# A change to a kernel

A Trainium2 kernel in raw Bass for eight cores. Each change is traced through the code before it is run; then its result is given, and at the end why.

## The inputs

From the reference program:

~~~python
D_MODEL = 1024
BATCH = 1
SEQ = 16384
DEPTH = 1
W_A = 3 * D_MODEL // 2
CONV_K = 3
CHUNK = 128
DH_B = 128
H_B = D_MODEL // DH_B
W_B = H_B * DH_B
D_FF = 4 * D_MODEL
N_PROJ = 3 * W_A + 2 * W_B + 2 * D_MODEL
LN_EPS = 1e-5
ALPHA = (2.0 * DEPTH) ** 0.25
BETA = (8.0 * DEPTH) ** -0.25
OFF_BA = 0
OFF_CA = OFF_BA + W_A
OFF_HA = OFF_CA + W_A
OFF_UB = OFF_HA + W_A
OFF_VB = OFF_UB + W_B
OFF_GA = OFF_VB + W_B
OFF_GB = OFF_GA + D_MODEL
kernel_name = "hybrid_shortconv_gmlp_deepnorm_encoder"
def setup_inputs(seed: int = 0) -> dict:
    key = jax.random.key(seed)
    ks = jax.random.split(key, 20)
    L = DEPTH
    def nrm(k, shape, scale):
        return jax.random.normal(k, shape, jnp.float32) * scale
    return {
        "x": nrm(ks[0], (BATCH, SEQ, D_MODEL), 1.0),
        "w_in": nrm(ks[1], (L, D_MODEL, N_PROJ), D_MODEL ** -0.5),
        "b_gate": nrm(ks[2], (L, 2 * D_MODEL), 0.02),
        "conv_w": nrm(ks[3], (L, CONV_K, W_A), CONV_K ** -0.5),
        "v_norm_g": 1.0 + nrm(ks[4], (L, W_B), 0.02),
        "v_norm_b": nrm(ks[5], (L, W_B), 0.02),
        "w_s": nrm(ks[6], (L, H_B, CHUNK, CHUNK), CHUNK ** -0.5),
        "b_s": 1.0 + nrm(ks[7], (L, H_B, CHUNK), 0.02),
        "w_pa": nrm(ks[8], (L, W_A, D_MODEL), W_A ** -0.5),
        "w_pb": nrm(ks[9], (L, W_B, D_MODEL), W_B ** -0.5),
        "w_o": nrm(ks[10], (L, D_MODEL, D_MODEL), BETA * D_MODEL ** -0.5),
        "ln1_g": 1.0 + nrm(ks[11], (L, D_MODEL), 0.02),
        "ln1_b": nrm(ks[12], (L, D_MODEL), 0.02),
        "w_ff1": nrm(ks[13], (L, D_MODEL, D_FF), BETA * D_MODEL ** -0.5),
        "w_ff2": nrm(ks[14], (L, D_FF, D_MODEL), BETA * D_FF ** -0.5),
        "ln2_g": 1.0 + nrm(ks[15], (L, D_MODEL), 0.02),
        "ln2_b": nrm(ks[16], (L, D_MODEL), 0.02),
    }
~~~

## The kernel

This version passes the check below. Parts that the changes do not touch are left out, as marked.

~~~python
import numpy as np
import concourse.bass as bass
import concourse.mybir as mybir
from concourse.bass_utils import run_bass_kernel_spmd
from contextlib import ExitStack
F32 = mybir.dt.float32
BF16 = mybir.dt.bfloat16
AF = mybir.ActivationFunctionType
ALU = mybir.AluOpType
NCORES = 8
D = 1024
SEQ = 16384
TOK = SEQ // NCORES
T = 1024
ST = TOK // T
W_A = 1536
D_FF = 4096
OFF_BA, OFF_CA, OFF_HA, OFF_UB, OFF_VB, OFF_GA, OFF_GB = 0, 1536, 3072, 4608, 5632, 6656, 7680
LN_EPS = 1e-5
ALPHA = float(2.0 ** 0.25)
NS = 8
TW = 1040
TH = T + 2
THIRD = TH // 3
N_WARM = 10
CV_CW0, CV_CW1, CV_CW2, CV_BGA, CV_BGB, CV_VG, CV_VB = 0, 12, 24, 36, 44, 52, 60
NCV = 84
PIECES = tuple((k, 1) for k in range(8))
W_PIECES = (tuple((k, 1) for k in range(8)), ((0, 1), (1, 1), (2, 1), (3, 1), (4, 2), (6, 2)))
F2_ORDER = ("M5", "M3", "M2", "M6", "M4", "M1", "M7")
F2_PLAIN = {"M2": 0, "M5": 1}
F2_PLACE = {"M3": 0, "M4": 1, "M1": 2, "M6": 3, "M7": 4}
F2_BY_CHUNK = ("M5", "M3", "M2", "M6", "M4")
def weight_blocks():
    blocks = []
    def add(name, k0, nk, cols):
        blocks.append((name, k0, nk, cols))
        return len(blocks) - 1
    p = {"A": [None] * 6, "U": [None] * 4, "YZ": [], "F1": [], "F2": []}
    def add_a(g):
        ch = ((OFF_CA + g * 256, 256), (OFF_HA + g * 256, 256))
        lo = add("w_in", 0, 4, ch)
        hi = add("w_in", 4, 4, ch)
        p["A"][g] = (lo, hi, add("w_in", 0, 8, ((OFF_BA + g * 256, 256),)))
    def add_u(g):
        p["U"][g] = add("w_in", 0, 8, ((OFF_UB + g * 256, 256),))
    for g in range(5):
        add_a(g)
    add_u(0)
    add_u(1)
    add_a(5)
    add_u(2)
    add_u(3)
    for g in range(4):
        c = ((g * 256, 256),)
        p["YZ"].append((
            add("w_pa", 0, 6, c),
            add("w_pa", 6, 6, c),
            add("w_in", 0, 8, ((OFF_GA + g * 256, 256),)),
            add("w_pb", 0, 8, c),
            add("w_in", 0, 8, ((OFF_GB + g * 256, 256),)),
        ))
    p["F1"] = [add("w_ff1", 0, 8, ((g * 256, 256),)) for g in range(16)]
    p["F2"] = [[add("w2q" if m in F2_PLAIN else "scratch", q * 4, 4, ((0, 512),)) for q in range(4)] for m in F2_ORDER]
    return blocks, p
W_BLOCKS, W_PLAN = weight_blocks()
NBLK = len(W_BLOCKS)
NWB = W_PLAN["F2"][0][0]
BY_SP = [name == "scratch" for name, _, _, _ in W_BLOCKS]
OPENED = (0, 1, 3, 4)
def third_no(st, ca, i):
    return (24 if st else 0) + (ca - (0 if st else 4)) * 3 + i
def ab_no(st, ca, half):
    return (st * 12 + ca) * 2 + half
def y_no(st, oc, name, half):
    at = ("ya", "ga", "yb", "gb").index(name)
    return st * 64 + oc * 8 + (half * 4 + at if oc == 7 else at * 2 + half)
def gate_no(st, oc, name, half):
    at = ("ga", "gb").index(name)
    return st * 32 + oc * 4 + (half * 2 + at if oc == 7 else at * 2 + half)
def f1_no(st, fc, half):
    return st * 64 + (half * 16 + fc if fc < 16 else 32 + (fc - 16) * 2 + half)
V_SLOTS = {(5, 0): 0, (5, 2): 1, (6, 0): 2, (6, 1): 3, (6, 2): 4, (7, 0): 5, (7, 1): 6, (7, 2): 7}
V_AT = {tt: at for at, tt in V_SLOTS.items()}
def side_bank(st, at):
    ca, slot = at
    return 2 * ((third_no(st, ca, 2) + 1) % 2) if slot == 2 else 4
def side_steps(st, ca, slot):
    if st and 1 <= ca <= 4 and slot == 2:
        yield "tail", ca - 1, 0
    if (ca, slot) in V_SLOTS:
        yield "v", V_SLOTS[ca, slot], 0
    if st == 0 and (ca, slot) == (6, 3):
        yield "cc", 0, 0
    if (ca, slot) == (7, 3):
        yield "wide", 1, 0
    if ca >= 8:
        yield "su", 2 * (ca - 8) + slot // 2, slot % 2
def a_steps(st):
    for ca in range(0 if st else 4, 12):
        for i in range(3):
            yield "third", ca, i
            if i:
                yield from side_steps(st, ca, i - 1)
        yield "conv", ca, 0
        yield from side_steps(st, ca, 2)
        for half in range(2):
            yield "b", ca, half
        yield from side_steps(st, ca, 3)
Y_ORDER = [(name, half) for name in ("ya", "ga", "yb", "gb") for half in range(2)]
Y_ORDER_END = [(name, half) for half in range(2) for name in ("ya", "ga", "yb", "gb")]
def y_steps():
    for oc in range(8):
        for name, half in (Y_ORDER_END if oc == 7 else Y_ORDER):
            yield oc, name, half
O_EARLY = ((), (("mid", 0),), (("xbf", 0), ("mid", 1)), (("xbf", 1), ("mid", 2)), (("xbf", 2), ("mid", 3)),
           (("xbf", 3),), (("mid", 4),), (("xbf", 4), ("mid", 5)))
O_LATE = {0: (("xbf", 5), ("mid", 6)), 3: (("xbf", 6), ("mid", 7)), 6: (("xbf", 7),)}
def f1_steps():
    for half in range(2):
        for fc in range(16):
            yield fc, half
    for fc in range(16, 32):
        for half in range(2):
            yield fc, half
F2_BANK = {"M5": 0, "M3": 4, "M2": 0, "M6": 4, "M4": 0, "M1": 4, "M7": 4}
F2_INTO = {
    "M5": ((0, 1, 1, True), (0, 0, -1, True)),
    "M3": ((0, 1, 1, False),),
    "M2": ((1, 0, 1, True), (1, 1, -1, True)),
    "M6": ((1, 1, 1, False),),
    "M4": ((1, 0, 1, False), (0, 0, 1, False)),
    "M1": ((1, 1, 1, False),),
    "M7": ((0, 0, 1, False),),
}
N_INTO = 4 * sum(len(v) for v in F2_INTO.values())
def into_done(st, m, t):
    n = st * N_INTO
    for other in F2_ORDER[:F2_ORDER.index(m)]:
        n += 4 * len(F2_INTO[other])
    if st == ST - 1 and (m == "M7" or (m, t) == ("M1", 3)):
        n += 1
    return n + (t + 1) * len(F2_INTO[m])
def m_no(st, m, t):
    return st * 28 + F2_ORDER.index(m) * 4 + t
PRE_A = {5: 0, 7: 1, 9: 2, 11: 3}
PRE_Y = {1: 4, 2: 5, 3: 6, 4: 7, 5: 8, 6: 9}
PRE_F = {9: 10, 17: 11, 25: 12, 33: 13, 41: 14, 49: 15}
N_EARLY = 10
def pre_buffer(k):
    if k % 2:
        return 1, k // 2
    return (0, k // 2) if k < N_EARLY else (2, (k - N_EARLY) // 2)
AFF_AT = {12 + 3 * tt: tt for tt in range(8)}
def agg_no(st, tt):
    return st * 8 + (tt - 4 if tt >= 4 else tt + 4)
END_DVE = (5, 7, 1, 2, 3)
END_POOL = (4, 6, 0)
END_ACT = (4, 5, 6, 7, 1, 0, 2, 3)
O_FIRST = (2, 3, 0, 1, 4, 5, 6, 7)
O_SECOND = (2, 3, 4, 5, 6, 7, 0, 1)
O_BANKS = (3, 4, 5, 0, 3, 4, 6, 7)
O_HALO_BANKS = (2, 2, 1, 2)
SCALE_AT = {0: 1, 1: 2, 3: 3, 2: 4}
def block_uses():
    uses = {}
    for g, (lo, hi, b) in enumerate(W_PLAN["A"]):
        uses[lo] = uses[hi] = ("ch", g, 0)
        uses[b] = ("b", g, 0)
    for g, u in enumerate(W_PLAN["U"]):
        uses[u] = ("u", g, 0)
    for g, ids in enumerate(W_PLAN["YZ"]):
        for i, name in zip(ids, ("ya", "ya", "ga", "yb", "gb")):
            uses[i] = (name, g, 0)
    for g, i in enumerate(W_PLAN["F1"]):
        uses[i] = ("f1", g, 0)
    for n, ids in enumerate(W_PLAN["F2"]):
        for q, i in enumerate(ids):
            uses[i] = ("f2", n, q)
    return uses
USES = block_uses()
def build_program():
    nc = bass.Bass("TRN2", target_bir_lowering=False)
    x_d = nc.dram_tensor("x", [TOK, D], F32, kind="ExternalInput").ap()
    xh_d = nc.dram_tensor("xhT", [128, ST * 16], F32, kind="ExternalInput").ap()
    xT_d = nc.dram_tensor("xT", [ST * 1024, T], F32, kind="ExternalInput").ap()
    w0_d = nc.dram_tensor("wfirst", [2 * 1024, 512], F32, kind="ExternalInput").ap()
    wb_d = nc.dram_tensor("wblk", [NWB * 128, 2048], F32, kind="ExternalInput").ap()
    w2_d = nc.dram_tensor("w2q", [16 * 128, 2048], F32, kind="ExternalInput").ap()
    sc_d = nc.dram_tensor("scratch", [5 * 4 * 128, 2048], BF16, kind="Internal").ap()
    wg_d = nc.dram_tensor("wbig", [2 * 128, 8192], F32, kind="ExternalInput").ap()
    cv_d = nc.dram_tensor("colvecs", [128, NCV], F32, kind="ExternalInput").ap()
    wsT_d = nc.dram_tensor("wsT", [128, 1024], F32, kind="ExternalInput").ap()
    bs_d = nc.dram_tensor("bsrow", [1, 1024], F32, kind="ExternalInput").ap()
    g2_d = nc.dram_tensor("ln2g", [1, 1024], F32, kind="ExternalInput").ap()
    b2_d = nc.dram_tensor("ln2b", [1, 1024], F32, kind="ExternalInput").ap()
    g1_d = nc.dram_tensor("ln1g", [1, 1024], F32, kind="ExternalInput").ap()
    b1_d = nc.dram_tensor("ln1b", [1, 1024], F32, kind="ExternalInput").ap()
    y_d = nc.dram_tensor("y", [TOK, D], F32, kind="ExternalOutput").ap()
    with ExitStack() as es:
        def sb(name, shape, dt):
            return es.enter_context(nc.sbuf_tensor(name, shape, dt))
        def sem(name):
            return es.enter_context(nc.semaphore(name))
        def sems(name, n):
            return [sem(f"{name}{i}") for i in range(n)]
        regP = sb("regP", [128, 32768], BF16)
        regQ = sb("regQ", [128, 8192], F32)
        regR = sb("regR", [128, 8, TW], BF16)
        ring = sb("ring", [128, NS, 2048], BF16)
        bigW = sb("bigW", [128, 8, 1024], BF16)
        t4 = [sb(f"t4_{i}", [128, 1032], F32) for i in range(5)]
        t2 = [sb(f"t2_{i}", [128, 512], F32) for i in range(4)]
# ... lines 214 to 217 left out
        ones = sb("ones", [128, 128], F32)
        xhf = sb("xhf", [128, ST * 16], F32)
        hy = sb("hy", [128, 4, 4], F32)
        colv = sb("colv", [128, NCV], F32)
# ... lines 222 to 226 left out
        ps = es.enter_context(nc.psum_tensor("ps", [128, 8, 512], F32))
# ... lines 228 to 268 left out
        a_neg, a_sq, a_relu, a_root, a_u = sem("a_neg"), sem("a_sq"), sem("a_relu"), sem("a_root"), sem("a_u")
# ... lines 270 to 277 left out
        def landed(i):
            return 16 * sum(1 for j in range(i % NS, i + 1, NS) if j not in OPENED and BY_SP[j % NBLK] == BY_SP[i % NBLK])
        def block(st, b):
            i = st * NBLK + b
            nk, ncol = W_BLOCKS[b][2], sum(n for _, n in W_BLOCKS[b][3])
            return ring[:, i % NS, 0:nk * ncol].rearrange("p (k n) -> p k n", k=nk)
# ... lines 284 to 299 left out
        with nc.Block() as block_:
            @block_.tensor
            def _(e):
                def group(bank, pairs, done=None, n=512, o=0):
                    for k, (l, r) in enumerate(pairs):
                        i = e.matmul(ps[:, bank, o:o + n], lhsT=l, rhs=r, start=k == 0, stop=k == len(pairs) - 1)
                    if done is not None:
                        i.then_inc(done, 1)
                def slot_ready(st, b):
                    i = st * NBLK + b
                    if i not in OPENED:
                        e.wait_ge((l_fslot if BY_SP[b] else l_slot)[i % NS], landed(i))
                def opening():
                    first = [[ring[:, 3 * s + i, :].rearrange("p (k n) -> p k n", k=4) for i in range(2)] for s in range(2)]
                    def part(s, gi, kc, start, stop):
                        j, half, kind = gi // 4, gi // 2 % 2, gi % 2
                        return e.matmul(ps[:, gi, :], lhsT=first[s][kc // 4][:, kc % 4, kind * 256 + j * 128:kind * 256 + (j + 1) * 128],
                                        rhs=xT[:, kc, half * 512:(half + 1) * 512], start=start, stop=stop)
                    def halo(ca, n):
                        kind, kc, j = n // 8, n % 8, ca % 2
                        return e.matmul(ps[:, O_HALO_BANKS[ca], 2 * kind:2 * kind + 2],
                                        lhsT=first[ca // 2][kc // 4][:, kc % 4, kind * 256 + j * 128:kind * 256 + (j + 1) * 128],
                                        rhs=xT[:, kc, T:TH], start=kc == 0, stop=kc == 7)
# ... lines 323 to 387 left out
                    for k in range(8):
                        ca, half, bank = k // 2, k % 2, O_BANKS[k]
                        WB = block(0, W_PLAN["A"][ca // 2][2])
# ... lines 391 to 413 left out
                def stage_a(st):
                    for kind, a, b in a_steps(st):
                        if kind == "third":
# ... lines 417 to 429 left out
                            for p in range(2):
                                if t in (0, 1):
                                    e.wait_ge(*((d_a, 4), (a_hy, 3), (a_hy, 4), (d_a, 5))[2 * t + p])
                                elif t in (24, 25):
                                    e.wait_ge(d_f2, into_done(0, "M4", bank + p))
                                elif i == 0 and ca - 1 in (5, 6, 7):
                                    e.wait_ge(a_gv, st * 8 + V_SLOTS[ca - 1, 2] + 1)
                                elif i == 0 and ca - 1 >= 8:
                                    e.wait_ge((d_m, a_gu)[p], st * 16 + 4 * (ca - 1 - 8) + 3)
                                else:
                                    e.wait_ge((a_c, d_ch)[p], t - 1)
                                group(bank + p, [((lo if kc < 4 else hi)[:, kc % 4, p * 256 + j * 128:p * 256 + (j + 1) * 128], xT[:, kc, i * THIRD:(i + 1) * THIRD]) for kc in range(8)],
                                      pe_ch, THIRD)
                        elif kind == "b":
                            ca, half = a, b
                            ib = W_PLAN["A"][ca // 2][2]
                            W = block(st, ib)
                            if ca % 2 == 0 and half == 0:
                                slot_ready(st, ib)
                            if st and ca == 0:
                                e.wait_ge(d_f2, into_done(0, "M7", 2 + half))
                            else:
                                e.wait_ge(d_a, ab_no(st, ca, half) - 1)
                            group(6 + half, [(W[:, kc, (ca % 2) * 128:(ca % 2 + 1) * 128], xT[:, kc, half * 512:(half + 1) * 512]) for kc in range(8)], pe_b)
                        elif kind == "v":
                            tt = a
                            ts = slice(tt * 128, (tt + 1) * 128)
                            bank = side_bank(st, V_AT[tt])
                            if V_AT[tt][1] == 2:
                                e.wait_ge(a_c, third_no(st, V_AT[tt][0], 2))
                                e.wait_ge(d_ch, third_no(st, V_AT[tt][0], 2))
                            elif tt == 0:
                                e.wait_ge(l_wide, 32 * st + 16)
                                if st:
                                    e.wait_ge(d_f2, into_done(0, "M7", 1))
                                else:
                                    e.wait_ge(d_a, 6)
                            elif st == 0 and tt == 5:
                                e.wait_ge(d_cc, 8)
                            else:
                                e.wait_ge(a_gv, st * 8 + tt)
                            for kc in range(8):
                                for c in range(2):
                                    i = e.matmul(ps[:, bank + c, :], lhsT=xT[:, kc, ts], rhs=bigW[:, kc, c * 512:(c + 1) * 512], start=kc == 0, stop=kc == 7)
                            i.then_inc(pe_v, 1)
                        elif kind == "cc":
                            e.wait_ge(p_mem, 3)
                            e.wait_ge(l_wsf, 16)
                            e.wait_ge(a_gv, 5)
                            for h in range(8):
                                i = e.matmul(ps[:, 4 + h // 4, (h % 4) * 128:(h % 4 + 1) * 128], lhsT=ones[:], rhs=wsf[:, h * 128:(h + 1) * 128], start=True, stop=True)
                            i.then_inc(pe_cc, 1)
                        elif kind == "su":
                            h, half = a, b
                            n = st * 16 + h * 2 + half
                            U = block(st, W_PLAN["U"][h // 2])
                            at = (8 + h // 2, h % 2 * 2 + half)
                            bank = side_bank(st, at)
                            if (h, half) == (0, 0):
                                e.wait_ge(l_ws, 16)
                                e.wait_ge(a_gv, st * 8 + 8)
                            elif at[1] == 2:
                                e.wait_ge(a_c, third_no(st, at[0], 2))
                                e.wait_ge(d_ch, third_no(st, at[0], 2))
                            else:
                                e.wait_ge(d_m, n - (at[1] == 3))
                            if h == 0:
                                e.wait_ge(a_vn, st * 8 + half * 4 + 4)
                            for c in range(4):
                                i = e.matmul(ps[:, bank, c * 128:(c + 1) * 128], lhsT=vn_sb[:, half * 4 + c, h * 128:(h + 1) * 128], rhs=wsTb[:, h, :], start=True, stop=True)
                            i.then_inc(pe_s, 1)
                            if h % 2 == 0 and half == 0:
                                slot_ready(st, W_PLAN["U"][h // 2])
                            if (h, half) != (0, 0) and at[1] != 2:
                                e.wait_ge(a_gu, n - (at[1] == 3))
                            group(bank + 1, [(U[:, kc, (h % 2) * 128:(h % 2 + 1) * 128], xT[:, kc, half * 512:(half + 1) * 512]) for kc in range(8)], pe_u)
                def stage_y(st):
                    for oc, name, half in y_steps():
                        ids = W_PLAN["YZ"][oc // 2]
                        js = slice((oc % 2) * 128, (oc % 2 + 1) * 128)
                        hs = slice(half * 512, (half + 1) * 512)
                        bank = 2 * ("ya", "ga", "yb", "gb").index(name) + half
                        fresh = oc % 2 == 0 and half == 0
                        if name == "ya":
                            if oc == 0:
                                e.wait_ge(d_a, ab_no(st, 11, half) + 1)
                                e.wait_ge((d_m, a_gu)[half], st * 16 + 15)
                            else:
                                e.wait_ge(d_gate, gate_no(st, oc - 1, "ga", half) + 1)
                            if fresh:
                                slot_ready(st, ids[0])
                                slot_ready(st, ids[1])
                            p0, p1 = block(st, ids[0]), block(st, ids[1])
                            group(bank, [((p0 if k < 6 else p1)[:, k % 6, js], a_sb[:, k, hs]) for k in range(12)], pe_y)
                        elif name == "yb":
                            if oc == 0:
                                e.wait_ge(d_bb, st * 16 + 15 + half)
                                e.wait_ge(*((d_m, st * 16 + 16), (a_gu, st * 16 + 16))[half])
                            else:
                                e.wait_ge(d_gate, gate_no(st, oc - 1, "gb", half) + 1)
                            if fresh:
                                slot_ready(st, ids[3])
                            W = block(st, ids[3])
                            group(bank, [(W[:, k, js], bb_sb[:, k, hs]) for k in range(8)], pe_y)
                        else:
                            if oc == 0 and name == "ga":
                                e.wait_ge(*((a_c, third_no(st, 11, 2) + 1), (d_ch, third_no(st, 11, 2) + 1))[half])
                            elif oc == 0:
                                e.wait_ge(d_a, ab_no(st, 11, half) + 1)
                            else:
                                e.wait_ge(a_sig, gate_no(st, oc - 1, name, half) + 1)
                            ig = ids[2 if name == "ga" else 4]
                            if fresh:
                                slot_ready(st, ig)
                            W = block(st, ig)
                            group(bank, [(W[:, k, js], xT[:, k, hs]) for k in range(8)], pe_y)
                def stage_o(st):
                    e.wait_ge(l_wide, 32 * st + 32)
                    for tt in range(8):
                        ts = slice(tt * 128, (tt + 1) * 128)
                        bank = 2 * (tt % 4)
                        if tt % 4 == 0:
                            e.wait_ge(d_z, st * 16 + 15 + tt // 4)
                        if tt in (0, 2):
                            e.wait_ge(d_gate, gate_no(st, 7, ("ga", "gb")[tt // 2], 1) + 1)
                        elif tt in (1, 3):
                            e.wait_ge(a_sig, gate_no(st, 7, ("ga", "gb")[tt // 2], 1) + 1)
                        else:
                            e.wait_ge(d_o, st * 8 + tt - 3)
                        for kc in range(8):
                            for c in range(2):
                                i = e.matmul(ps[:, bank + c, :], lhsT=z_sb[:, kc, ts], rhs=bigW[:, kc, c * 512:(c + 1) * 512], start=kc == 0, stop=kc == 7)
                        i.then_inc(pe_o, 1)
                def stage_f1(st):
                    for fc, half in f1_steps():
                        n = f1_no(0, fc, half)
                        ib = W_PLAN["F1"][fc // 2]
                        W = block(st, ib)
                        if fc == 0:
                            for tt in range(half * 4, half * 4 + 4):
                                e.wait_ge(l_x1T[tt], 16 * st + 16)
                        if fc % 2 == 0 and half == 0:
                            slot_ready(st, ib)
                        if n < 8:
                            e.wait_ge(d_o, st * 8 + 4 + n // 2 + 1)
                        else:
                            e.wait_ge(a_relu, st * 64 + n - 7)
                        group(n % 8, [(W[:, kc, (fc % 2) * 128:(fc % 2 + 1) * 128], x1T[:, kc, half * 512:(half + 1) * 512]) for kc in range(8)], pe_f1)
                def stage_f2(st):
                    for g, m in enumerate(F2_ORDER):
                        left = {"M5": xs, "M3": hid[:, 0:16, 0:512], "M2": xs, "M6": hid[:, 0:16, 512:1024],
                                "M4": hid[:, 16:32, 512:1024], "M1": hid[:, 0:16, 0:512], "M7": hid[:, 16:32, 0:512]}[m]
                        onto = m in ("M6", "M7")
                        def operands_ready(q):
                            slot_ready(st, W_PLAN["F2"][g][q])
                            if m in ("M5", "M2", "M6"):
                                e.wait_ge(d_x, st * 20 + {"M5": 0, "M2": 4, "M6": 8}[m] + q + 1)
                            elif q == 0 and m == "M3":
                                e.wait_ge(d_hid, st * 64 + 64)
                            elif q == 0 and m in ("M1", "M7"):
                                e.wait_ge(d_x, st * 20 + {"M7": 16, "M1": 20}[m])
                        def bank_ready(t):
                            if m in ("M5", "M3"):
                                e.wait_ge(a_relu, st * 64 + 56 + F2_BANK[m] + t + 1)
                            else:
                                e.wait_ge(d_f2, into_done(st, {"M2": "M5", "M6": "M3", "M4": "M2", "M1": "M6", "M7": "M1"}[m], t))
                        def product(q, t, k, bank, c=0, n=512):
                            W = block(st, W_PLAN["F2"][g][q])
                            return e.matmul(ps[:, bank, 0:n], lhsT=left[:, 4 * q + k, t * 128:(t + 1) * 128], rhs=W[:, k, c:c + n],
                                            start=q == 0 and k == 0 and not onto, stop=q == 3 and k == 3, skip_group_check=onto)
                        if m in F2_BY_CHUNK:
                            for q in range(4):
                                operands_ready(q)
                                for t in range(4):
                                    if q == 0:
                                        bank_ready(t)
                                    for k in range(4):
                                        i = product(q, t, k, F2_BANK[m] + t)
                                    if q == 3:
                                        i.then_inc(pe_f2, 1)
                                if q < 3:
                                    i.then_inc(pe_fq, 1)
                            continue
                        for t in range(4):
                            bank_ready(t)
                            split = st == ST - 1 and t == 3
                            if split and m == "M1":
                                e.wait_ge(d_f2, into_done(st, "M4", 3))
                            for c, n, bank in ((0, 256, 3), (256, 256, 7)) if split else ((0, 512, F2_BANK[m] + t),):
                                for q in range(4):
                                    if t == 0:
                                        operands_ready(q)
                                    for k in range(4):
                                        i = product(q, t, k, bank, c, n)
                                    if t == 3 and q < 3 and (c or not split):
                                        i.then_inc(pe_fq, 1)
                                if m == "M7" or not split or c:
                                    i.then_inc(pe_f2, 1)
                opening()
                for st in range(ST):
                    stage_a(st)
                    stage_y(st)
                    stage_o(st)
                    stage_f1(st)
                    stage_f2(st)
            @block_.scalar
            def _(e):
                def scale(ca, hc, cv):
                    e.activation(out=cv[:, 0:1024], in_=hc[:, 1:1025], func=AF.Identity, scale=colv[:, CV_CW1 + ca:CV_CW1 + ca + 1]).then_inc(a_scale, 1)
                def edge(hc):
                    e.activation(out=hc[:, 0:1], in_=hc[:, 1026:1027], func=AF.Copy).then_inc(a_edge, 1)
                def place_halo(st):
                    e.activation(out=xT[:, :, T:TH], in_=xhf[:, st * 16:(st + 1) * 16].rearrange("p (k n) -> p k n", k=8), func=AF.Copy).then_inc(a_xh, 1)
                def opening():
                    e.wait_ge(d_zero, 1)
                    e.activation(out=junk2[:], in_=regP[:, 0:8], func=AF.Copy)
                    for i in range(2):
                        e.wait_ge(l_sw[i], 16)
                        e.activation(out=ring[:, 0, i * 512:i * 512 + 256], in_=sw[:, i * 512:i * 512 + 256], func=AF.Copy).then_inc(a_cast, 1)
                    e.wait_ge(l_xh, 16)
                    place_halo(0)
                    for s in range(2):
                        for gi in (0, 2, 4, 6):
                            j, half = gi // 4, gi // 2 % 2
                            e.wait_ge((pe_o1, pe_o2)[s], gi + 1)
                            e.activation(out=hcs[2 * s + j][:, 1 + half * 512:513 + half * 512], in_=ps[:, gi, :], func=AF.Copy).then_inc(a_spill, 1)
                    e.wait_ge(l_cv, 16)
                    def halo_copy(ca):
                        e.wait_ge(pe_oh, ca + 1)
                        e.activation(out=hy[:, ca, :], in_=ps[:, O_HALO_BANKS[ca], 0:4], func=AF.Copy).then_inc(a_hy, 1)
                    def opened_edge(ca):
                        e.wait_ge(d_halo, ca + 1)
                        edge(hcs[ca])
                    e.wait_ge(p_mul, 2)
                    scale(0, hcs[0], cvs[0])
                    e.wait_ge(p_mul, 4)
                    scale(1, hcs[1], cvs[1])
                    halo_copy(0)
                    opened_edge(0)
                    halo_copy(1)
                    opened_edge(1)
                    e.wait_ge(p_mul, 7)
                    scale(3, hcs[3], cvs[3])
                    halo_copy(2)
                    opened_edge(2)
                    e.wait_ge(p_mul, 8)
                    scale(2, hcs[2], cvs[2])
                    halo_copy(3)
                    opened_edge(3)
                def norm(st, tt):
                    e.wait_ge(p_v, 3 * (st * 8 + tt) + 3)
                    e.activation(out=vn_sb[:, tt, :], in_=rq[tt], func=AF.Identity, scale=stat[tt][:, 15:16], bias=stat[tt][:, 21:22]).then_inc(a_vn, 1)
                def stage_a(st):
                    for kind, a, b in a_steps(st):
                        if kind == "third":
                            ca, i = a, b
                            t = third_no(st, ca, i)
                            hc = t4[ca % 2]
                            e.wait_ge(pe_ch, 2 * t + 1)
                            if i == 0:
                                e.wait_ge(d_tap, 2 * (st * 12 + ca) - (6 if (st, ca) in ((0, 4), (0, 5)) else 2))
                            e.activation(out=hc[:, 1 + i * THIRD:1 + (i + 1) * THIRD], in_=ps[:, 2 * (t % 2), 0:THIRD], func=AF.Copy).then_inc(a_c, 1)
                        elif kind == "conv":
                            ca = a
                            e.wait_ge(d_ch, third_no(st, ca, 2) + 1)
                            edge(t4[ca % 2])
                            if st and ca == 0:
                                e.wait_ge(d_aff, 8)
                            elif (st, ca) == (0, 4):
                                e.wait_ge(d_tap, 2 * 2 + 2)
                            elif (st, ca) == (0, 5):
                                e.wait_ge(d_tap, 2 * 3 + 2)
                            elif st and ca == 1:
                                e.wait_ge(d_a, ab_no(0, 11, 1) + 1)
                            else:
                                e.wait_ge(d_a, ab_no(st, ca - 2, 1) + 1)
                            scale(ca, t4[ca % 2], t4[2 + ca % 2])
                        elif kind == "v":
                            tt = a
                            e.wait_ge(pe_v, st * 8 + tt + 1)
                            if st:
                                e.wait_ge(l_y[tt], 16)
                            elif tt < 4:
                                e.wait_ge(p_mul, 8)
                            elif tt < 6:
                                e.wait_ge(d_a, 8)
                            else:
                                e.wait_ge(d_cc, 8)
                            e.activation(out=rq[tt].rearrange("p (a b) -> p a b", a=2), in_=ps[:, side_bank(st, V_AT[tt]):side_bank(st, V_AT[tt]) + 2, :], func=AF.Gelu_apprx_tanh).then_inc(a_gv, 1)
                            if tt:
                                norm(st, tt - 1)
                        elif kind == "su":
                            h, half = a, b
                            n = st * 16 + h * 2 + half
                            if n == st * 16:
                                norm(st, 7)
                            e.wait_ge(pe_u, n + 1)
                            if n % 16 >= 2:
                                e.wait_ge(d_bb, n - 1)
                            elif st:
                                e.wait_ge(d_hid, 64)
                            e.activation(out=t2[2 * (n % 2)][:], in_=ps[:, side_bank(st, (8 + h // 2, h % 2 * 2 + half)) + 1, :], func=AF.Gelu_apprx_tanh).then_inc(a_gu, 1)
                def stage_y(st):
                    for oc, name, half in y_steps():
                        if name in ("ya", "yb"):
                            continue
                        at = ("ga", "gb").index(name)
                        bank = 2 + 4 * at + half
                        e.wait_ge(pe_y, y_no(st, oc, name, half) + 1)
                        if oc == 0:
                            e.wait_ge(d_bb, st * 16 + 16)
                        else:
                            e.wait_ge(d_z, st * 16 + (oc - 1) * 2 + half + 1)
                        e.activation(out=t2[2 * at + half][:], in_=ps[:, bank, :], func=AF.Sigmoid,
                                     bias=colv[:, (CV_BGA, CV_BGB)[at] + oc:(CV_BGA, CV_BGB)[at] + oc + 1]).then_inc(a_sig, 1)
                def stage_o(st):
                    if st == 0:
                        e.wait_ge(l_sc[0], 32 * 5)
                    for tt in range(8):
                        e.wait_ge(d_o, st * 8 + tt + 1)
                        e.activation(out=st1[tt][:, 1:2], in_=st1[tt][:, 0:1], func=AF.Copy, scale=-1.0 / D).then_inc(a_neg, 1)
                        e.wait_ge(a_neg, st * 8 + tt + 1)
                        e.activation(out=junk, in_=rq[tt], func=AF.Square, bias=st1[tt][:, 1:2], accum_out=st1[tt][:, 2:3]).then_inc(a_sq, 1)
                def stage_f1(st):
                    for fc, half in f1_steps():
                        n = f1_no(st, fc, half)
                        e.wait_ge(pe_f1, n + 1)
                        if n % 64 < 4:
                            e.wait_ge(d_z, st * 16 + 16)
                        else:
                            e.wait_ge(d_hid, n - 3)
                        e.activation(out=t2[n % 4][:], in_=ps[:, n % 8, :], func=AF.Relu).then_inc(a_relu, 1)
                opening()
                for st in range(ST):
                    stage_a(st)
                    stage_y(st)
                    stage_o(st)
                    stage_f1(st)
                    if st + 1 < ST:
                        place_halo(st + 1)
                    else:
                        for tt in END_ACT:
                            if tt in END_POOL:
                                e.wait_ge(p_m, END_POOL.index(tt) + 1)
                                e.activation(out=rq[tt], in_=rq[tt], func=AF.Identity, scale=st2[tt][:, 21:22], bias=st2[tt][:, 22:23]).then_inc(a_u, 1)
                            else:
                                e.wait_ge(d_agg, agg_no(st, tt) + 1)
                                e.activation(out=st2[tt][:, 20:21], in_=st2[tt][:, 19:20], func=AF.Sqrt, bias=chalf[:, 1:2]).then_inc(a_root, 1)
            @block_.vector
            def _(e):
                def taps(ca, hc, cv, n):
                    e.scalar_tensor_tensor(out=cv[:, 0:1024], in0=hc[:, 0:1024], scalar=colv[:, CV_CW0 + ca:CV_CW0 + ca + 1], in1=cv[:, 0:1024], op0=ALU.mult, op1=ALU.add).then_inc(d_tap, 1)
                    e.wait_ge(d_tap, 2 * n + 1)
                    e.scalar_tensor_tensor(out=cv[:, 0:1024], in0=hc[:, 2:1026], scalar=colv[:, CV_CW2 + ca:CV_CW2 + ca + 1], in1=cv[:, 0:1024], op0=ALU.mult, op1=ALU.add).then_inc(d_tap, 1)
                def a_out(st, ca, half, bank, cv):
                    n = ab_no(st, ca, half)
                    e.wait_ge(pe_b, n + 1)
                    e.wait_ge(d_tap, 2 * (st * 12 + ca) + 2)
                    e.tensor_tensor(out=a_sb[:, ca, half * 512:(half + 1) * 512], in0=ps[:, bank, :], in1=cv[:, half * 512:(half + 1) * 512], op=ALU.mult).then_inc(d_a, 1)
                def opening():
                    e.memset(regP[:, 0:512], 0.0).then_inc(d_zero, 1)
                    for i in range(2):
                        e.wait_ge(l_sw[i], 16)
                        e.tensor_copy(out=ring[:, 0, i * 512 + 256:(i + 1) * 512], in_=sw[:, i * 512 + 256:(i + 1) * 512]).then_inc(d_cast, 1)
                    for s in range(2):
                        for gi in (1, 3, 5, 7):
# ... lines 796 to 810 left out
                    def halo_mul(ca):
                        e.wait_ge(a_hy, ca + 1)
                        e.tensor_tensor(out=hcs[ca][:, 1025:1027], in0=hy[:, ca, 0:2], in1=hy[:, ca, 2:4], op=ALU.mult).then_inc(d_halo, 1)
                    def opened_taps(ca):
                        e.wait_ge(a_scale, SCALE_AT[ca])
                        e.wait_ge(a_edge, ca + 1)
                        taps(ca, hcs[ca], cvs[ca], ca)
# ... lines 818 to 833 left out
                def norm2(st, tt):
                    ending = st == ST - 1
                    n = 8 + END_DVE.index(tt) if ending else agg_no(st, tt)
                    e.wait_ge(d_agg, agg_no(st, tt) + 1)
# ... lines 838 to 849 left out
                def form_operands(k):
                    at, earlier = pre_buffer(k)
                    b, c = raw[at], summed[at]
                    e.wait_ge(l_raw[at], 16 * earlier + 16)
                    e.tensor_tensor(out=c[:, 0, :], in0=b[:, 0, :], in1=b[:, 1, :], op=ALU.add).then_inc(d_pre, 1)
                    e.tensor_tensor(out=c[:, 1:3, :], in0=b[:, 0:2, :], in1=b[:, 2:4, :], op=ALU.add).then_inc(d_pre, 1)
                    e.wait_ge(d_pre, 4 * k + 2)
                    e.tensor_tensor(out=b[:, 2, :], in0=b[:, 2, :], in1=b[:, 1, :], op=ALU.subtract).then_inc(d_pre, 1)
                    e.tensor_tensor(out=b[:, 3, :], in0=b[:, 3, :], in1=b[:, 0, :], op=ALU.subtract).then_inc(d_pre, 1)
# ... lines 859 to 942 left out
                def stage_o(st):
                    for tt in range(8):
                        ln1(st, O_EARLY[tt])
                        r3 = rq[tt].rearrange("p (a b) -> p a b", a=2)
                        bank = 2 * (tt % 4)
                        e.wait_ge(l_x[tt], 16 * st + 16)
                        e.wait_ge(pe_o, st * 8 + tt + 1)
                        e.scalar_tensor_tensor(out=r3, in0=r3, scalar=ALPHA, in1=ps[:, bank:bank + 2, :], op0=ALU.mult, op1=ALU.add, accum_out=st1[tt][:, 0:1]).then_inc(d_o, 1)
# ... lines 951 to 970 left out
                def stage_f2(st):
                    ending = st == ST - 1
                    def into(m, t, c=0, w=512, more=0):
                        e.wait_ge(pe_f2, m_no(st, m, t) + 1 + (more if m == "M7" else 0))
                        for j, (rows, col, sign, first) in enumerate(F2_INTO[m]):
                            tt = 4 * rows + t
# ... lines 977 to 986 left out
                    def stats(tt, col, done, c=0, w=512, o=0):
                        e.wait_ge(d_f2, done)
                        e.bn_stats(out=st2[tt][:, o:o + 6], in_=rq[tt][:, col * 512 + c:col * 512 + c + w]).then_inc(d_st2, 1)
                    for t in range(4):
                        into("M5", t)
                    e.wait_ge(d_hid, st * 64 + 64)
                    for k in (0, 4, 8, 12):
# ... lines 994 to 997 left out
                    for t in range(4):
                        stats(t, 1, into("M3", t), o=6)
                    for k in (0, 4, 8, 12):
                        e.tensor_tensor(out=hid[:, 16 + k:20 + k, 0:512], in0=hid[:, 16 + k:20 + k, 0:512], in1=hid[:, 16 + k:20 + k, 512:1024], op=ALU.subtract).then_inc(d_x, 1)
                    for t in range(4):
                        into("M2", t)
                    for k in (0, 4, 8, 12):
                        e.tensor_tensor(out=hid[:, k:k + 4, 0:512], in0=hid[:, k:k + 4, 0:512], in1=hid[:, 16 + k:20 + k, 512:1024], op=ALU.add).then_inc(d_x, 1)
                    for t in range(4):
                        into("M6", t)
                    for t in range(4):
                        stats(4 + t, 0, into("M4", t) - 1)
                    def aggregate(tt, n, o=12):
                        e.wait_ge(d_st2, st * 16 + n)
                        e.bn_aggr(out=st2[tt][:, 18:20], in_=st2[tt][:, 0:o]).then_inc(d_agg, 1)
                        if not ending or tt in END_POOL:
                            e.wait_ge(d_agg, agg_no(st, tt) + 1)
                            e.tensor_scalar(out=st2[tt][:, 20:21], in0=st2[tt][:, 19:20], scalar1=LN_EPS, scalar2=None, op0=ALU.add).then_inc(d_eps, 1)
                    for t in range(4):
                        if ending and t == 3:
                            into("M1", 3, 0, 256)
                            stats(7, 1, into("M1", 3, 256, 256), o=6)
                        else:
                            stats(4 + t, 1, into("M1", t), o=6)
                        aggregate(4 + t, 9 + t)
                        if ending and 4 + t in END_DVE:
                            norm2(st, 4 + t)
                    for t in range(3 if ending else 4):
                        stats(t, 0, into("M7", t))
                        aggregate(t, 13 + t)
                        if not ending:
# ... lines 1029 to 1031 left out
                    if ending:
                        stats(3, 0, into("M7", 3, 0, 256), 0, 256)
                        stats(3, 0, into("M7", 3, 256, 256, 1), 256, 256, 12)
                        aggregate(3, 17, 18)
                    if ending:
# ... lines 1037 to 1046 left out
                opening()
                for st in range(ST):
                    stage_a(st)
                    stage_y(st)
# ... lines 1051 to 1054 left out
            def _(e):
                def load_first(s, c):
                    k0, n = W_PIECES[s][c]
                    o = (k0 % 4) * 512
                    r0 = s * 1024 + k0 * 128
                    e.dma_start(out=ring[:, 3 * s + k0 // 4, o:o + n * 512], in_=w0_d[r0:r0 + n * 128, :].rearrange("(p k) n -> p (k n)", k=n)).then_inc(l_w0[s][c], 16)
                def load_xT(st, kc):
                    r0 = st * 1024 + kc * 128
                    e.dma_start(out=xT[:, kc, 0:T], in_=xT_d[r0:r0 + 128, :]).then_inc(l_xT[kc], 16)
                def load_block(i):
                    if i >= ST * NBLK or BY_SP[i % NBLK]:
                        return
                    nk, ncol = W_BLOCKS[i % NBLK][2], sum(n for _, n in W_BLOCKS[i % NBLK][3])
# ... lines 1068 to 1076 left out
                def load_wide(k):
                    e.dma_start(out=bigW[:].rearrange("p k n -> p (k n)"), in_=wg_d[k * 128:(k + 1) * 128, :]).then_inc(l_wide, 16)
                def load_raw(k):
                    if k > 15:
                        return
                    at, earlier = pre_buffer(k)
                    if earlier:
                        e.wait_ge(l_sc[at], 32 * earlier)
                    elif at == 2:
                        e.wait_ge(d_a, ab_no(0, 11, 1) + 1)
                    e.dma_start(out=raw[at], in_=w2_d[k * 128:(k + 1) * 128, :].rearrange("p (s n) -> p s n", s=4)).then_inc(l_raw[at], 16)
# ... lines 1088 to 1115 left out
                def stage_a(st):
                    o = st * NBLK + NS
                    for kind, a, b in a_steps(st):
# ... lines 1119 to 1121 left out
                        elif kind == "b" and b == 1:
                            if a % 2:
                                load_block(o + W_PLAN["A"][a // 2][2])
                            if st and a == 0:
                                e.wait_ge(pe_f2, m_no(st - 1, "M2", 3) + 1)
                                load_wide(0)
                            if st == 0 and PRE_A.get(a, 0):
# ... lines 1129 to 1144 left out
                def stage_y(st):
                    o = st * NBLK + NS
                    for oc, name, half in y_steps():
                        if oc % 2 and half:
                            pa0, pa1, ga, pb, gb = W_PLAN["YZ"][oc // 2]
                            if name == "ya":
                                load_block(o + pa0)
                                load_block(o + pa1)
                            else:
                                load_block(o + {"ga": ga, "yb": pb, "gb": gb}[name])
                        if st == 0 and (name, half) == ("ga", 1) and oc in PRE_Y:
                            load_raw(PRE_Y[oc] + 1)
                def root1(st, ops):
                    for what, tt in ops:
                        if what == "mid":
                            s1 = st1[tt]
                            e.wait_ge(d_var, st * 8 + tt + 1)
                            e.tensor_tensor(out=s1[:, 4:5], in0=s1[:, 3:4], in1=chalf[:, 0:1], op=ALU.pow).then_inc(p_ln1, 1)
                def stage_o(st):
                    for tt in range(8):
                        root1(st, O_EARLY[tt])
                def stage_f1(st):
                    o = st * NBLK + NS
                    for fc, half in f1_steps():
                        root1(st, O_LATE.get(f1_no(0, fc, half), ()))
                        if fc % 2 and half:
                            load_block(o + W_PLAN["F1"][fc // 2])
                        if st == 0 and f1_no(0, fc, half) in PRE_F:
                            load_raw(PRE_F[f1_no(0, fc, half)] + 1)
                def stage_f2(st):
                    o = st * NBLK + NS
                    if st + 1 < ST:
                        e.wait_ge(pe_f1, st * 64 + 64)
                        for kc in range(8):
                            load_xT(st + 1, kc)
                    for b in W_PLAN["F2"][F2_ORDER.index("M2")]:
                        load_block(st * NBLK + b)
                    def root2(tt, n):
                        e.wait_ge(d_eps, n + 1)
                        e.tensor_tensor(out=st2[tt][:, 21:22], in0=st2[tt][:, 20:21], in1=chalf[:, 0:1], op=ALU.pow).then_inc(p_ln2, 1)
                    if st + 1 < ST:
                        for tt in range(4, 8):
                            root2(tt, agg_no(st, tt))
# ... lines 1188 to 1203 left out
                opening()
                for st in range(ST):
                    stage_a(st)
                    stage_y(st)
# ... lines 1208 to 1211 left out
            def _(e):
                def store(st, tt, c=0, n=1024):
                    r0 = st * T + tt * 128
                    return e.dma_start(out=y_d[r0:r0 + 128, c:c + n], in_=rq[tt][:, c:c + n])
# ... lines 1216 to 1223 left out
                def store_operands(k):
                    at, _ = pre_buffer(k)
                    cols = slice(k % 4 * 512, k % 4 * 512 + 512)
                    e.wait_ge(d_pre, 4 * k + 4)
                    e.dma_start(out=sc_by_part[:, 0:2, k // 4, cols], in_=raw[at][:, 2:4]).then_inc(l_sc[at], 16)
                    e.dma_start(out=sc_by_part[:, 2:5, k // 4, cols], in_=summed[at]).then_inc(l_sc[at], 16)
                for st in range(ST):
                    for kind, a, b in a_steps(st):
                        if kind == "tail":
# ... lines 1233 to 1260 left out
                    for g, m in enumerate(F2_ORDER):
                        for q in range(4) if m in F2_PLACE else ():
# ... lines 1263 to 1265 left out
                            e.dma_start(out=ring[:, i % NS, :], in_=sc_d[r0:r0 + 128, :]).then_inc(l_fslot[i % NS], 16)
                    if st + 1 < ST:
                        for tt in range(4, 8):
                            e.wait_ge(d_n2, agg_no(st, tt) + 1)
# ... lines 1270 to 1283 left out
_NC_CACHE = {}
def _pieces(m, pieces):
    n = m.shape[1]
    return np.concatenate([m[k0 * 128:(k0 + c) * 128].reshape(c, 128, n).transpose(1, 0, 2).reshape(c * 128, n) for k0, c in pieces], axis=0)
def _host_layout(x, conv_w, b_gate, v_norm_g, v_norm_b, w_s, b_s, ln1_g, ln1_b):
# ... lines 1289 to 1303 left out
    for c in range(NCORES):
        xc = np.ascontiguousarray(xs[c * TOK:(c + 1) * TOK])
        rows = []
        halos = []
        for st in range(ST):
            g0 = c * TOK + st * T
            rows.append(_pieces(xpad[g0 + 1:g0 + T + 1].T, PIECES))
# ... lines 1311 to 1313 left out
def _block_layout(mats):
    wblk = np.zeros((NWB, 128, 2048), np.float32)
    for i, (name, k0, nk, cols) in enumerate(W_BLOCKS[:NWB]):
        rows = mats[name][k0 * 128:(k0 + nk) * 128]
        sub = np.concatenate([rows[:, c:c + n] for c, n in cols], axis=1)
        flat = sub.reshape(nk, 128, -1).transpose(1, 0, 2).reshape(128, -1)
        wblk[i, :, 0:flat.shape[1]] = flat
    return wblk.reshape(NWB * 128, 2048)
def _quarters(w):
    q = w.reshape(2, 16, 128, 2, 512)
    return np.stack([q[0, :, :, 0], q[1, :, :, 1], q[0, :, :, 1], q[1, :, :, 0]], axis=2).reshape(16 * 128, 2048)
def _wide_layout(w):
    return w.reshape(8, 128, 1024).transpose(1, 0, 2).reshape(128, 8192)
# ... lines 1327 to 1354 left out
~~~

## The check

Each version is built for the chip and then run in the instruction-level simulator with its race detector on. The run must end, and the outputs must be finite and agree with the reference within bounds. A version can fail by a data race, a semaphore race, a deadlock, NaN or inf, wrong values, a read of memory that it has not written, or a refusal by the build. The simulator fills memory that was never written with NaN and refuses most reads of bytes that still belong to an earlier tile.

## Change 1, to the kernel above

~~~diff
--- before.py
+++ after.py
@@ -30,7 +30,7 @@
 F2_ORDER = ("M5", "M3", "M2", "M6", "M4", "M1", "M7")
 F2_PLAIN = {"M2": 0, "M5": 1}
 F2_PLACE = {"M3": 0, "M4": 1, "M1": 2, "M6": 3, "M7": 4}
-F2_BY_CHUNK = ("M5", "M3", "M2", "M6", "M4")
+F2_BY_CHUNK = ()
 def weight_blocks():
     blocks = []
     def add(name, k0, nk, cols):
@@ -612,7 +612,7 @@
                             continue
                         for t in range(4):
                             bank_ready(t)
-                            split = st == ST - 1 and t == 3
+                            split = st == ST - 1 and m in ("M1", "M7") and t == 3
                             if split and m == "M1":
                                 e.wait_ge(d_f2, into_done(st, "M4", 3))
                             for c, n, bank in ((0, 256, 3), (256, 256, 7)) if split else ((0, 512, F2_BANK[m] + t),):
~~~

### Trace

1. Hunk one: `F2_BY_CHUNK` becomes `()`, so M5, M3, M2, M6 and M4 leave the q-outer path for the t-outer path. This touches PSUM banks 0..3 and 4..7, ring slots, `pe_f2`, `pe_fq`, and the waits on `d_x`, `d_hid`, `a_relu`, `d_f2` and `l_slot`/`l_fslot`. Hunk two: `split` also requires `m in ("M1", "M7")`; it touches the column halves, banks 3 and 7, and `pe_f2`/`pe_fq` counts.

2. Does the split stay right? For M1 and M7 the new expression equals the old one. For M5 at st=1, t=3 it is False, so the loop runs once with `(0, 512, F2_BANK[m] + t)`, that is bank 3. For M3 it is bank 7. Five products therefore keep full-width banks, as `into("M5", t)` with default `c=0, w=512` expects.

3. Are the counts unchanged? Old M5: `pe_fq` rises after q=0,1,2, and `pe_f2` four times in q=3. New M5: t=0,1,2 give one `pe_f2` each; at t=3, `q < 3 and (c or not split)` gives three `pe_fq`, then the fourth `pe_f2`. The totals are 3 and 4 per product, and 28 `pe_f2` per supertile before the extra M7 half, matching `m_no` = `st * 28 + index * 4 + t`.

4. Do the increments keep their meaning? The `pe_fq` for q now fires after product(q, t=3, k=3), by which point t=0..2 have also used chunk q. The Trainium skill states that matmuls start and complete in program order, so chunk q is consumed for all t. The `freed` lines are left out; a count per chunk stays true, only later. What weakens is `pe_f2` at t<3: it formerly implied chunks 0..2 consumed for every t. A printed consumer relying on this is sought in steps 6 and 7.

5. Can four chunks at once exceed the ring? Blocks before F2 number 18+4+20+16 = 58. M5 is blocks 58..61 in slots 2..5; M3 is 62..65 in slots 6,7,0,1; M2 is 66..69 in slots 2..5; M6 is back in 6,7,0,1. The four chunks of one product occupy four distinct slots, and their previous tenants are eight blocks older. M5 replaces F1 blocks 50..53 and M2 replaces M5. No chunk of a product needs another chunk of that product released, so t=0 can collect all four. At st=1 the start is 86+58=144, slot 0, with the same separation.

6. Does `xs` get overwritten under M5? The vector queue runs `into("M5", t)` for t=0..3, each waiting `pe_f2`, before the loop at `for k in (0, 4, 8, 12)` whose body is partly left out. Passing t=3 means all M5 matmuls ended. For `hid[:, k:k + 4, 0:512]` (M1's operand), the earlier PE reader is M3, and `into("M3", 3)` precedes the write. M7's operand, `hid[:, 16 + k...0:512]`, has no earlier F2 matmul reader. M4's left side is only read by the vector engine.

7. Other printed readers of `pe_f2`: Pool's `load_wide(0)` waits `m_no(st - 1, "M2", 3) + 1`, the last M2 increment, which means all of M2 is complete in either order. That closes by t=3.

8. Banks: M5 t=0 waits `a_relu` 57, t=3 waits 60; M3 waits 61..64. M2 t waits `into_done(st, "M5", t)`. M6 waits M3's, M4 waits M2's. Each comes before the first matmul into that bank, and DVE drains bank t while PE writes bank t+1, a different bank. M6 and M7 keep `start` False by `not onto`, M6 adding to M3's bank after M3's read; the others start at q=0, k=0, once per bank. Nothing interleaves two groups in a bank.

9. Operand waits: `operands_ready(q)` runs at t=0 for q=0..3, before that q's matmuls, and later t inherit it. M5 needs `d_x` 1..4, M2 5..8, M6 9..12. Could this cycle? M5 t=0 finishes only after `d_x` 4, but the old order needed it before any M5 `pe_f2` too, and `into("M5", 0)` waits on that `pe_f2`; so on DVE's in-order queue `d_x` 4 must precede it. The same reasoning holds for M2 and M6 with their own `into`. M3's `d_hid` 64 needs no M3 result: DVE waits on it before `into("M3", 0)`.

10. M1 split at t=3 uses bank 3 after `into_done(st, "M4", 3)` and bank 7 after M6's; M4 t=3 now ends in bank 3 likewise. This is closed.

11. The riskiest change is the later `pe_fq` with the weaker early `pe_f2`; the M5 `into` loop through t=3 and the t=3 placement of `pe_fq` close it. `freed` and some DVE lines are unseen, which leaves a small doubt. Forecast: it passes.

Verdict before the run: it passes the check (chance of passing: 94 in 100).

### Result

The version passed the check. It also gave the right result on a Trainium2 chip.

## Why change 1 passed

A near version failed with a data race:

~~~text
PsumBankConflict: PSUM bank conflict (core 0): PE WRITE(ps) and the earlier Activation READ(ps) both use PSUM bank 7, partitions 0-31, and nothing orders them: the earlier instruction is Activation instruction #413 and engine PE is only synchronized with Activation instructions through #412.
Prior Instruction I-7655 : ACT Activation out=[dt.float32@t2_3_set:[[512, 128], [1, 512]]] in=[dt.float32@ps_set+3584:[[4096, 128], [1, 512]], 0, 1, 0] func=ActivationFunctionType.Relu  update:S[a_relu]++1
[cut]
~~~

From that version to this one:

~~~diff
--- before.py
+++ after.py
@@ -613,5 +613,5 @@
                         for t in range(4):
                             bank_ready(t)
-                            split = st == ST - 1 and t == 3
+                            split = st == ST - 1 and m in ("M1", "M7") and t == 3
                             if split and m == "M1":
                                 e.wait_ge(d_f2, into_done(st, "M4", 3))
~~~

The easiest break was M5's last tile in the last supertile. With `F2_BY_CHUNK` empty, M5 reaches the `split` line. In the near version, `st == ST - 1 and t == 3` alone sent its second half to bank 7 through `(256, 256, 7)`, while `bank_ready(3)` waits only for `a_relu` at `st * 64 + 60`. Bank 7's last F1 reader is the ReLU n=63, which raises the count to `st * 64 + 64`. The message shows a PE write against that kind of read: a Relu into `t2_3` from bank 7. Counted through the printed scalar block, activation #413 is the ReLU n=63 of the last supertile, and M5's c=256 half at t=3 is the first PE write into bank 7 after F1's own. PE was synchronized through #412 but not #413; `d_x` waits likely supplied the part beyond count 60.

With `m in ("M1", "M7")`, M5's t=3 uses only `F2_BANK[m] + t` = 3, and bank 7 is first written by M3 at t=3, after `a_relu` 64.

The rule is in the Trainium skill's PSUM page and in the message: two engines must be ordered per bank and 32-partition quadrant, even at different addresses. The new order also needs all four chunks at t=0; they sit in four distinct slots, and the `t == 3` condition raises `pe_fq` only at last use.

The trace in hindsight. The forecast was right. Steps 2 and 8 decided it: M5 at t=3 stays in bank 3 with `a_relu` 60, and bank 7 waits for 64 under M3.

Step 6 is false in "whose body is partly left out": after the loop header that follows `into("M5", t)` no body line is printed at all, so what it writes was a guess. The recounts hold: 58 blocks before F2, M5 at 58..61 in slots 2..5, 28 `pe_f2` per supertile before the extra M7 half, slot 0 at block 144.

Step 4 rested on the unseen `freed` lines; the simulator pass settles that doubt for the checker, and the correct chip result is separate evidence for that run.

To carry over. When PSUM products are moved onto a path that hard-codes banks for some tiles, check for each product and tile that its bank wait covers the last reader of every bank written, not only the bank the wait was computed for.
